# A change to a kernel

A Trainium2 kernel in raw Bass for eight cores. Each change is traced through the code before it is run; then its result is given, and at the end why.

## The inputs

From the reference program:

~~~python
D_MODEL = 1024
BATCH = 1
SEQ = 1024
DEPTH = 1
MEM_LEN = 256
MIX_WIDTH = D_MODEL
SGU_WIDTH = MIX_WIDTH // 2
SGU_GROUPS = 4
SGU_GROUP_DIM = SGU_WIDTH // SGU_GROUPS
CHUNK = 128
SB_WIDTH = MIX_WIDTH - SGU_WIDTH
SB_HEAD_DIM = 64
SB_HEADS = SB_WIDTH // SB_HEAD_DIM
Q_BLOCK = 128
XA_HEADS = 4
XA_HEAD_DIM = D_MODEL // XA_HEADS
D_FF = ((8 * D_MODEL // 3 + 127) // 128) * 128
IN_COLS = 2 * SGU_WIDTH + 3 * SB_WIDTH
EPS = 1e-6
kernel_name = "hybrid_sgu_stickbreaking_macaron_block"
_drawn_inputs = setup_inputs
def setup_inputs(seed: int = 0) -> dict:
    key = jax.random.key(seed)
    ks = iter(jax.random.split(key, 40))
    L, D, F = DEPTH, D_MODEL, D_FF
    def nrm(shape, scale):
        return jax.random.normal(next(ks), shape, jnp.float32) * scale
    def gain(shape):
        return 1.0 + nrm(shape, 0.02)
    return {
        "x": nrm((BATCH, SEQ, D), 1.0),
        "mem": nrm((BATCH, MEM_LEN, D), 1.0),
        "ffn1_pre_g": gain((L, D)),
        "ffn1_post_g": gain((L, D)),
        "ffn1_w_gate": nrm((L, D, F), D ** -0.5),
        "ffn1_w_up": nrm((L, D, F), D ** -0.5),
        "ffn1_w_down": nrm((L, F, D), F ** -0.5),
        "mix_pre_g": gain((L, D)),
        "mix_post_g": gain((L, D)),
        "w_in": nrm((L, D, IN_COLS), D ** -0.5),
        "sgu_norm_g": gain((L, SGU_GROUPS, SGU_GROUP_DIM)),
        "sgu_norm_b": nrm((L, SGU_GROUPS, SGU_GROUP_DIM), 0.02),
        "sgu_w_s": nrm((L, SGU_GROUPS, CHUNK, CHUNK), CHUNK ** -0.5),
        "sgu_b_s": 1.0 + nrm((L, SGU_GROUPS, CHUNK), 0.02),
        "sgu_out_g": gain((L, SGU_WIDTH)),
        "sb_out_g": gain((L, SB_WIDTH)),
        "w_out": nrm((L, MIX_WIDTH, D), MIX_WIDTH ** -0.5),
        "xa_pre_g": gain((L, D)),
        "xa_post_g": gain((L, D)),
        "mem_norm_g": gain((L, D)),
        "xa_w_q": nrm((L, D, XA_HEADS * XA_HEAD_DIM), D ** -0.5),
        "xa_w_kv": nrm((L, D, 2 * XA_HEADS * XA_HEAD_DIM), D ** -0.5),
        "xa_w_o": nrm((L, XA_HEADS * XA_HEAD_DIM, D), (XA_HEADS * XA_HEAD_DIM) ** -0.5),
        "ffn2_pre_g": gain((L, D)),
        "ffn2_post_g": gain((L, D)),
        "ffn2_w_gate": nrm((L, D, F), D ** -0.5),
        "ffn2_w_up": nrm((L, D, F), D ** -0.5),
        "ffn2_w_down": nrm((L, F, D), F ** -0.5),
        "final_norm_g": gain((L, D)),
    }
def setup_inputs(seed=0):
    import zlib
    import numpy as np
    out = dict(_drawn_inputs(seed))
    spreads = {}
    factors = {'ffn1_pre_g': 3.788,
     'ffn1_post_g': 5.889,
     'mix_pre_g': 3.41,
     'mix_post_g': 4.324,
     'sgu_norm_g': 8.0,
     'sgu_norm_b': 22.224,
     'sgu_b_s': 7.769,
     'sgu_out_g': 6.225,
     'sb_out_g': 5.747,
     'xa_pre_g': 5.025,
     'xa_post_g': 19.06,
     'mem_norm_g': 3.277,
     'ffn2_pre_g': 86.186,
     'ffn2_post_g': 176.425,
     'final_norm_g': 20.539}
    for name, (base, spread) in spreads.items():
        noise = np.random.default_rng([zlib.crc32(name.encode()), seed]).standard_normal(out[name].shape)
        drawn = base * np.exp(spread * noise) if base else spread * noise
        out[name] = __import__('jax').numpy.asarray(drawn.astype(out[name].dtype))
    for name, factor in factors.items():
        out[name] = (out[name] * factor).astype(out[name].dtype)
    return out
~~~

## The kernel

This version passes the check below. Parts that the changes do not touch are left out, as marked.

~~~python
from contextlib import ExitStack
import concourse.bass as bass
from concourse import mybir
ACT = mybir.ActivationFunctionType
ALU = mybir.AluOpType
AX = mybir.AxisListType
F32 = mybir.dt.float32
F32R = mybir.dt.float32r
BF16 = mybir.dt.bfloat16
CORES = 8
P = 128
BANK = 512
EPS = 1e-6
MASKED = -1e30
def build(nc, a, out):
    S, D = a["x"].shape
    M = a["mem"].shape[1]
    FF = a["ffn1_w_gate"].shape[2]
    G, CH = a["sgu_w_s"].shape[1:3]
    SW = a["sgu_out_g"].shape[1]
    GD = SW // G
    SBW = a["sb_out_g"].shape[1]
    HD = 64
    SBH = SBW // HD
    XHEADS = 4
    XHD = D // XHEADS
    NT = S // P
    OWN = NT - 1
    NK = D // P
    NM = M // P
    NF = FF // P
    CHUNKS = NF // 2
    UNITS = 2 * CHUNKS
    PAIRS = NT // 2
    SLOT = 2 * D
    HALF = S // 2
    COLS = 256
    K_GROUPS = 2 * SBW // P
    XK_BLOCKS = D // COLS
    U_COLS, VG_COLS, Q_COLS = 0, SW, 2 * SW
    K_COLS, V_COLS = 2 * SW + SBW, 2 * SW + 2 * SBW
    assert S == D == 1024 and NF % 2 == 0 and CH == P and GD == P and HALF == BANK == SW == SBW and NM == 2
# ... lines 43 to 48 stand in the diff
            return ctx.enter_context(nc.semaphore(name))
        def sems(stage, *names):
            return {n: sem(f"{stage}_{n}") for n in names}
        def sb(name, shape, dt=F32):
            return ctx.enter_context(nc.sbuf_tensor(name, shape, dt))
# ... lines 54 to 66 stand in the diff
        ring_def_r = sb("ring_def_r", [P, 3, 2, SLOT], F32R)
        ring_a_r = sb("ring_a_r", [P, 2, SLOT], F32R)
        at_resid = sb("at_resid", [P, SLOT])
        ident = sb("ident", [P, P])
        ident_bf = sb("ident_bf", [P, P], BF16)
        causal_neg = sb("causal_neg", [P, P], BF16)
        ws_t, = overlay(("ws_t", [P, G, P], F32))
        square_out = sb("square_out", [P, D], BF16)
        probs_t, = overlay(("probs_t", [P, D], F32))
# ... lines 76 to 83 stand in the diff
            ("m_hi", [P, NK, M], F32R), ("m_lo", [P, NK, M], F32R))
        ring_gh, _, ring_i = overlay(("ring_gh", [P, 2, 2, SLOT], F32), ("past_gh", [P, 2 * SLOT], F32),
                                     ("ring_i", [P, 2, SLOT], F32))
        ring_gh_r, _, ring_i_r = overlay(("ring_gh_r", [P, 2, 2, SLOT], F32R), ("past_gh_r", [P, 2 * SLOT], F32R),
# ... lines 88 to 93 stand in the diff
        ring_j, xq_row, xq_t, probs = overlay(
            ("ring_j", [P, 2, SLOT], F32), ("xq_row", [P, D], F32), ("xq_t", [P, NK, P], F32),
            ("probs", [P, XHEADS, M], F32))
        ring_j_r, own_gate, own_hid, own_hid_hi, own_hid_lo = overlay(
            ("ring_j_r", [P, 2, SLOT], F32R), ("own_gate", [P, 2, COLS], F32), ("own_hid", [P, 2, COLS], F32),
            ("own_hid_hi", [P, 2, COLS], F32R), ("own_hid_lo", [P, 2, COLS], F32R))
        y = sb("y", [P, NT, D])
        h_own = y[:, OWN, :]
        v_sb, = overlay(("v_sb", [P, NT, SBW], F32))
        ring_k, = overlay(("ring_k", [P, 2, SLOT], F32))
        ring_k_r, = overlay(("ring_k_r", [P, 2, SLOT], F32R))
        hid_ring, = overlay(("hid_ring", [P, 2, 2, S], F32))
        hid_ring_r = sb("hid_ring_r", [P, 2, 2, S], F32R)
        product_1, sum_2, sum_3 = overlay(("product_1", [P, HALF], F32), ("sum_2", [P, HALF], F32),
                                          ("sum_3", [P, HALF], F32))
        normed = sb("normed", [P, 2, D])
        projected = normed[:, 1, :]
        b12_raw, = overlay(("b12_raw", [P, 2, BANK], F32))
        gain_post = sb("gain_post", [P, D])
        gain_pre = sb("gain_pre", [P, D])
        ps = ctx.enter_context(nc.psum_tensor("ps", [P, 8, BANK], F32))
        def bank(b, n=1):
            return ps[:, b:b + n, :].rearrange("p b c -> p (b c)")
        def turn_bank(t):
            return bank(4 + 2 * (t % 2), 2)
        x_in = a["x"]
        hid_dram = nc.dram_tensor("hid_scratch", [CHUNKS, P, 2, S], F32, kind="Internal").ap()
        RIGHTS = ("b11", "b22", "t1", "t2", "t3", "t4", "b21")
        RIGHT_OF = {1: "b11", 2: "b21", 3: "b22", 4: "t4", 5: "t1", 6: "t2", 7: "t3"}
        SUM_OF = {5: 0, 6: 1, 7: 2, 3: 3}
        BANK_OF = {1: 1, 6: 1, 7: 1, 4: 1, 5: 2, 3: 2, 2: 0}
        GATHER_START = (1, 2, 5)
        products = [(1, 1)]
        for u in range(1, UNITS):
            products += [(u, 2), (u, 6), (u, 5), (u, 7)] + [(u + 1, 1)] * (u + 1 < UNITS) + [(u, 4), (u, 3)]
# ... lines 129 to 138 stand in the diff
                return block_sums[:, SUM_OF[p], :].rearrange("p (k c) -> p k c", c=P)
            k, c = {1: (0, 0), 2: (1, 0), 4: (1, 1)}[p]
            return unit_block(u, c, k)
        def unit_block(u, c, k):
            whole = unit_raw[:, u % 2, :].rearrange("p (k c) -> p k c", c=2 * P)
            return whole[:, k * NK // 2:(k + 1) * NK // 2, c * P:(c + 1) * P]
        def by_tiles(x):
            return x.rearrange("p (k c) -> p k c", c=P)
# ... lines 147 to 153 stand in the diff
        def first_bank(g, t):
            return bank(((2, 6), (2, 3))[g][t])
# ... lines 156 to 162 stand in the diff
        def t_place(p):
            return t_raw[:, (p + 1) % 2]
        FIRST = NT % GROUP
        GROUPS = [list(range(FIRST))] + [list(range(t, t + GROUP)) for t in range(FIRST, NT, GROUP)]
        PLACE = {t: (g, j) for g, tiles in enumerate(GROUPS) for j, t in enumerate(tiles)}
        def down_bank(g, j):
            return 6 - 2 * j if g == 0 else 2 * j
        def value_bank(t):
            return t % 4
        def hid_part(n, part, r=True):
            g = n // CHUNKS
            width = 2 * len(GROUPS[g]) * P
            return (hid_ring_r if r else hid_ring)[:, n % 2, part, 0:width]
        ring_mem = {"A": (ring_a[:, 0, :], ring_a_r[:, 1, :], ring_a_r[:, 0, :]),
                    "I": (ring_i[:, 0, :], ring_i_r[:, 1, :], ring_i_r[:, 0, :]),
                    "J": (ring_j[:, 0, :], ring_j_r[:, 1, :], ring_j_r[:, 0, :]),
                    "K": (ring_k[:, 0, :], ring_k_r[:, 1, :], ring_k_r[:, 0, :])}
        for j, name in enumerate("DEF"):
            ring_mem[name] = (ring_def[:, j, 0, :], ring_def_r[:, j, 1, :], ring_def_r[:, j, 0, :])
        for j, name in enumerate("GH"):
            ring_mem[name] = (ring_gh[:, j, 0, :], ring_gh_r[:, j, 1, :], ring_gh_r[:, j, 0, :])
        def block_cols(name, c0):
            w = a[name][0].rearrange("(k p) c -> p k c", p=P)
            half = NK // 2
            return lambda dst: [(dst.rearrange("p (k c) -> p k c", c=COLS)[:, i * half:(i + 1) * half, :],
                                 w[:, i * half:(i + 1) * half, c0:c0 + COLS]) for i in range(2)]
        def block_rows(name, k0, c0):
            w = a[name][0].rearrange("(k p) c -> p k c", p=P)
            return lambda dst: [(dst.rearrange("p (k c) -> p k c", c=BANK)[:, 2 * i:2 * i + 2, :],
                                 w[:, k0 + 2 * i:k0 + 2 * i + 2, c0:c0 + BANK]) for i in range(2)]
        def block_gate_up(k0, j):
            def parts(dst):
                dst = dst.rearrange("p (k g c) -> p k g c", g=2, c=COLS)
                return [(dst[:, :, i, :], a[f"ffn2_w_{n}"][0].rearrange("(k p) c -> p k c", p=P)
                         [:, k0:k0 + 4, j * COLS:(j + 1) * COLS]) for i, n in enumerate(("gate", "up"))]
            return parts
        def block_down(j):
            w = a["ffn2_w_down"][0].rearrange("(f p) c -> p f c", p=P)
            return lambda dst: [(dst[:, f * D:(f + 1) * D], w[:, 2 * j + f, :]) for f in range(2)]
        def block_first_down(i):
            w = a["ffn1_w_down"][0].rearrange("(f p) c -> p f c", p=P)
            return lambda dst: [(dst[:, f * D:(f + 1) * D], w[:, 2 * i + f, :]) for f in range(2)]
        stream = []
        def put(*blocks):
            stream.extend(blocks)
            return len(stream) - len(blocks)
        def both_halves(name, c0):
            return [block_rows(name, 4 * s, c0) for s in range(2)]
        N_FIRST_DOWN = put(*[block_first_down(i) for _ in GROUPS for i in range(CHUNKS)])
        N_V = put(*both_halves("w_in", V_COLS))
        N_K = put(*[block_cols("w_in", K_COLS + b * COLS) for b in range(SBW // COLS)])
        N_Q = put(*both_halves("w_in", Q_COLS))
        N_VG = put(*both_halves("w_in", VG_COLS))
        N_U = put(*both_halves("w_in", U_COLS))
        N_MK = [put(block_cols("xa_w_kv", 0)), put(block_cols("xa_w_kv", COLS))]
        N_MV = [put(*both_halves("xa_w_kv", D))]
        N_WO = put(*both_halves("w_out", 0), *both_halves("w_out", BANK))
        N_MK += [put(block_cols("xa_w_kv", b * COLS)) for b in range(2, XK_BLOCKS)]
        N_XQ = put(*both_halves("xa_w_q", 0), *both_halves("xa_w_q", BANK))
        N_MV.append(put(*both_halves("xa_w_kv", D + BANK)))
        N_XO = put(*both_halves("xa_w_o", 0), *both_halves("xa_w_o", BANK))
        N_GU = [put(block_gate_up(0, 0), block_gate_up(4, 0))]
        N_DOWN = []
        for j in range(CHUNKS):
            if j + 1 < CHUNKS:
                N_GU.append(put(block_gate_up(0, j + 1), block_gate_up(4, j + 1)))
            N_DOWN.append(put(block_down(j)))
        POOL_EARLY = [N_MK[1], N_MV[0], N_MV[0] + 1]
        POOL_LATE = N_DOWN[1:-1]
        POOL_SPLITS = POOL_EARLY + POOL_LATE
        places = list(("DGFEH" + "DAFE" * N_V)[:N_V] + "DA" + "FEDA" * 3 + "FEGHJK" + "DAFEGHJKDA"
                      + "FEGHIJKDA" * len(stream))
        places = places[:len(stream)]
        PREVIOUS = [max((m for m in range(n) if places[m] == places[n]), default=None) for n in range(len(stream))]
        USE = [places[:n].count(places[n]) for n in range(len(stream))]
        def ring_raw(n):
            return ring_mem[places[n]][0]
        def ring_hi(n):
            return ring_mem[places[n]][1]
        def ring_lo(n):
# ... lines 243 to 255 left out
        norm0 = sems("norm0", *PRE, "turned", "b_hi", "b_lo", "b12", "t_raw", "t_hi", "t_lo", "t_last")
# ... lines 257 to 264 left out
        mem_full = sem("mem_full")
        ffn = sems("ffn", "first_hi", "first_lo", "first", "left_hi", "left_lo", "sums", "product", "p1", "u2", "u3", "c11",
                   "c22", "c12", "gate", "hid", "stored", "hid_hi", "hid_lo", "down")
        mix = sems("mix", "v", "v_done", "k", "k_done", "q_done", "vg", "u", "bn", "stats", "rstd", "centred", "gained",
                   "vn", "mixed", "out_a", "const", "ws_raw", "masked", "ws_turned", "ws", "padded", "q_turned", "q_full")
        sb_att = sems("sb", "z", "beta", "keep", "suffix", "attn", "turned", "attn_t", "av")
        xkv = sems("xkv", "k", "k_done", "v", "v_done")
        xatt = sems("xatt", "q_done", "q_turned", "q_full", "logits", "max", "neg", "probs", "recip", "scaled", "turned",
                    "probs_t", "o", "o_hi", "o_full")
        out_rows = [sem(f"out_rows{cb}") for cb in range(2)]
        ffn2 = sems("ffn2", "half", "gate", "hid", "turned", "hid_hi", "hid_full")
        stored_out = sem("stored_out")
        block = ctx.enter_context(nc.Block())
        def last_tile_done(t):
            g, _ = PLACE[t]
            if t == GROUPS[g][-1]:
                return ring_used, (g + 1) * CHUNKS
            return ffn["down"], t - g + 1
        def value_done(t):
            return (ring_used, N_V + 2) if t == OWN else (mix["v"], t + 1)
        EARLY_KEYS = 4
        def mem_key_bank(j):
            return 7 if j < EARLY_KEYS else 6 + j % 2
        def mem_value_bank(cb, t):
            return (7, 3)[t] if cb == 0 else t
        @block.sync
        def _(sp):
            def x_tile_load(n):
                if n >= 4:
                    sp.wait_ge(norm0["normed"], n - 3)
                t = X_ORDER[n]
                sp.dma_start(x_rows[:, n % 4, :], x_in[t * P:(t + 1) * P, :]).then_inc(x_tile[n % 4], 16)
            def unit_load(u):
                if u == 2:
                    sp.wait_ge(ffn["first"], len(FIRST_PARTS))
                elif u > 2:
                    sp.wait_ge(ffn["left_lo"], NUMBER[u - 2, 4] + 1)
                    sp.wait_ge(ffn["sums"], 4 * (u - 2))
                w = a[f"ffn1_w_{('gate', 'up')[u % 2]}"][0].rearrange("(k p) c -> p k c", p=P)
                dst = unit_raw[:, u % 2, :].rearrange("p (k c) -> p k c", c=2 * P)
                for i in range(2):
                    k = slice(i * NK // 2, (i + 1) * NK // 2)
                    sp.dma_start(dst[:, k, :], w[:, k, u // 2 * 2 * P:(u // 2 + 1) * 2 * P]).then_inc(unit_full[u % 2], 16)
            def hid_store(i):
                sp.wait_ge(ffn["hid"], 4 * (i + 1))
                sp.dma_start(hid_dram[i], hid_out[:, :, :]).then_inc(ffn["stored"], 16)
            x_tile_load(0)
            sp.dma_start(gain_pre[:, :], a["ffn1_pre_g"].broadcast_to((P, D))).then_inc(norm0["gains"], 16)
            for n in range(1, 4):
                x_tile_load(n)
            unit_load(0)
            for n in range(4, NT):
                x_tile_load(n)
            unit_load(1)
            sp.dma_start(sgu_bc[:, 0, :], a["sgu_norm_g"][0].rearrange("(o g) d -> o (g d)", o=1)
                         .broadcast_to((P, SW))).then_inc(mix["const"], 16)
            sp.dma_start(sgu_bc[:, 1, :], a["sgu_norm_b"][0].rearrange("(o g) d -> o (g d)", o=1)
                         .broadcast_to((P, SW))).then_inc(mix["const"], 16)
            sp.dma_start(small[:, 0:G], a["sgu_b_s"][0].rearrange("g t -> t g"),
                         allow_slow_non_contiguous=True).then_inc(mix["const"], 16)
            for u in range(2, UNITS):
                unit_load(u)
                if u % 2 == 1:
                    hid_store(u // 2 - 1)
            def ring_load(n):
                if PREVIOUS[n] is not None:
                    sp.wait_ge(ring_used, PREVIOUS[n] + 1)
                for dst, src in stream[n](ring_raw(n)):
                    sp.dma_start(dst, src).then_inc(ring_full[places[n]], 16)
            def hid_load(n):
                g, i = divmod(n, CHUNKS)
                tiles = GROUPS[g]
                if n >= 2:
                    sp.wait_ge(ring_used, n - 1)
                src = hid_dram[i][:, :, tiles[0] * P:(tiles[-1] + 1) * P]
                sp.dma_start(hid_part(n, 0, False).rearrange("p (f t) -> p f t", f=2), src).then_inc(hid_full[n % 2], 16)
            sp.wait_ge(ffn["left_lo"], NUMBER[UNITS - 1, 4] + 1)
            sp.wait_ge(ffn["sums"], 4 * (UNITS - 1))
            ring_load(0)
            sp.wait_ge(ffn["product"], NUMBER[UNITS - 1, 2] + 1)
            hid_load(0)
            hid_load(1)
            ring_load(1)
            sp.wait_ge(ffn["product"], len(products) - LEFTS // 2)
            ring_load(2)
            sp.wait_ge(ffn["product"], len(products))
            ring_load(3)
            ring_load(4)
            hid_load(2)
            ring_load(5)
            hid_load(3)
            hid_store(CHUNKS - 1)
            hid_load(4)
            sp.wait_ge(ffn["stored"], 16 * CHUNKS)
            ring_load(6)
            for n in range(5, N_V):
                hid_load(n)
                ring_load(n + 2)
            first_g = places.index("G", N_K)
            ring_load(N_K)
            sp.wait_ge(norm1["normed"], NT - 1)
            sp.dma_start(ws_raw[:, :, :], a["sgu_w_s"][0].rearrange("g t s -> t g s")).then_inc(mix["ws_raw"], 16)
            sp.wait_ge(norm1["h"], NT)
            sp.dma_start(resid_a[:, :, :], a["mem"][0].rearrange("(t p) d -> p t d", p=P)).then_inc(mem_full, 16)
            for n in range(N_K + 1, first_g):
                ring_load(n)
            sp.wait_ge(sb_att["av"], SBH)
            for n in range(first_g, len(stream)):
                if n == places.index("I"):
                    sp.wait_ge(ring_used, N_MV[1] + 2)
                ring_load(n)
            for cb in range(2):
                at = slice(cb * BANK, (cb + 1) * BANK)
                sp.wait_ge(out_rows[cb], 1)
                sp.dma_start(out[:, at], projected[:, at]).then_inc(stored_out, 16)
            sp.wait_ge(stored_out, 32)
        CONSTANT_STEPS = 7
        own_steps = [CONSTANT_STEPS]
        def after(pool, op):
            own_steps[0] += 1
            op.then_inc(own_result, 1)
            pool.wait_ge(own_result, own_steps[0])
        def rstd_y(pool, s, t, width=D, n=None):
            pool.wait_ge(s["sum_y"], (t if n is None else n) + 1)
            after(pool, pool.tensor_scalar(sums[:, t:t + 1], sums[:, t:t + 1], 1.0 / width, EPS, ALU.mult, ALU.add))
            pool.tensor_tensor(rstd[:, t:t + 1], sums[:, t:t + 1], half_pow[:, 0:1], ALU.pow).then_inc(s["rstd_y"], 1)
        def rstd_h(pool, s, t, width=D, n=None):
            col = slice(NT + t, NT + t + 1)
            pool.wait_ge(s["sum_h"], (t if n is None else n) + 1)
            after(pool, pool.tensor_scalar(sums[:, col], sums[:, col], 1.0 / width, EPS, ALU.mult, ALU.add))
            pool.tensor_tensor(rstd[:, col], sums[:, col], half_pow[:, 0:1], ALU.pow).then_inc(s["rstd_h"], 1)
        @block.gpsimd
        def _(pool):
            pool.memset(half_pow[:, :], -0.5).then_inc(own_result, 1)
            pool.memset(ident[:, :], 0.0).then_inc(own_result, 1)
            pool.memset(ident_bf[:, :], 0.0).then_inc(own_result, 1)
            pool.memset(causal_neg[:, :], 0.0).then_inc(own_result, 1)
            pool.wait_ge(own_result, 4)
            for m in (ident, ident_bf):
                pool.affine_select(out=m[:, :], in_=m[:, :], compare_op=ALU.not_equal, fill=1.0, base=0,
                                   pattern=[[-1, P]], channel_multiplier=1).then_inc(own_result, 1)
            pool.affine_select(out=causal_neg[:, :], in_=causal_neg[:, :], compare_op=ALU.is_gt, fill=MASKED,
                               base=0, pattern=[[-1, P]], channel_multiplier=1).then_inc(own_result, 1)
            def block_sum(u, m):
                a11, a12, a21, a22 = (unit_block(u, c, k) for c in range(2) for k in range(2))
                s1, s2, s3, s4 = (by_tiles(block_sums[:, n, :]) for n in range(4))
                dst, x, z, op = ((s1, a21, a22, ALU.add), (s2, s1, a11, ALU.subtract),
                                 (s3, a11, a21, ALU.subtract), (s4, a12, s2, ALU.subtract))[m]
                if m == 0:
                    pool.wait_ge(unit_full[u % 2], 32 * (u // 2 + 1))
                if u > 1:
                    pool.wait_ge(ffn["left_lo"], NUMBER[u - 1, (5, 6, 7, 3)[m]] + 1)
                if m in (1, 3):
                    pool.wait_ge(ffn["sums"], 4 * (u - 1) + m)
                pool.tensor_tensor(dst, x, z, op).then_inc(ffn["sums"], 1)
            def x_sums(p):
                at = slice(p * P, (p + 1) * P)
                for m, name in enumerate(("t1", "t2", "t3", "t4")):
                    pool.wait_ge(norm0["t_hi"], 4 * p + m + 1)
                    pool.tensor_tensor(right(name, 1)[:, :, at], by_tiles(t_place(p)[:, m, :]),
                                       right(name, 0)[:, :, at].bitcast(F32), ALU.subtract).then_inc(norm0["t_lo"], 1)
            for n in range(4):
                rstd_h(pool, norm0, n)
            for b in range(2):
                pool.wait_ge(ffn["first_hi"], b + 1)
                pool.tensor_tensor(by_tiles(first_left(b, 1)), unit_block(0, b // 2, b % 2),
                                   by_tiles(first_left(b, 0).bitcast(F32)), ALU.subtract).then_inc(ffn["first_lo"], 1)
            for p in range(PAIRS - 1):
                for n in range(2 * p + 4, min(2 * p + 6, NT)):
# ... lines 434 to 458 left out
            pool.tensor_tensor(var, var, half_pow[:, 0:G], ALU.pow).then_inc(mix["rstd"], 1)
# ... lines 460 to 466 left out
            def own_rstd(k, col, summed, done):
# ... lines 468 to 472 left out
                pool.tensor_tensor(rstd[:, col:col + 1], both, half_pow[:, 0:1], ALU.pow).then_inc(own_norm[done], 1)
# ... lines 474 to 482 left out
        def _(act):
# ... lines 484 to 501 left out
            def x_square(n):
                act.wait_ge(x_tile[n % 4], 16 * (n // 4 + 1))
                square_sum(x_rows[:, n % 4, :], NT + n, norm0["sum_h"], n + 1)
            def x_blocks(p):
# ... lines 506 to 511 left out
                if p >= 2:
                    act.wait_ge(norm0["b_lo"], blocks_done(1))
                    act.wait_ge(norm0["t_raw"], 4 * (p - 1))
# ... lines 515 to 517 left out
                if p % 2:
# ... lines 519 to 523 left out
                    act.activation(b12_pairs(b12_split[:, 0]), b12_raw_pairs, ACT.Copy).then_inc(norm0["b_hi"], 1)
            def x_sums(p):
                at = slice(p * P, (p + 1) * P)
                for m, name in enumerate(("t1", "t2", "t3", "t4")):
                    act.wait_ge(norm0["t_raw"], 4 * p + m + 1)
                    act.activation(right(name, 0)[:, :, at], by_tiles(t_place(p)[:, m, :]), ACT.Copy)\
                       .then_inc(norm0["t_hi"], 1)
            def first_gate(part):
                g, t = FIRST_PARTS[part]
                act.wait_ge(ffn["first"], part + 1)
                act.activation(gate_act[:, :, g * 2 * P:(g + 1) * 2 * P].rearrange("p (c t) x -> p t c x", t=2)[:, t],
                               first_bank(g, t).rearrange("p (c x) -> p c x", c=2), ACT.Silu).then_inc(ffn["gate"], 1)
            def next_left_hi(q):
                u, p = products[q]
                if q >= LEFTS:
                    act.wait_ge(ffn["product"], q - LEFTS + 1)
                elif left_slot(q) == LEFTS // 2:
# ... lines 541 to 569 left out
            def gate_in_place(c, i, quarter):
                act.wait_ge(ffn[c], 2 * i)
                act.activation(gate_act[:, quarter, :], gate_act[:, quarter, :], ACT.Silu).then_inc(ffn["gate"], 1)
# ... lines 573 to 581 left out
            for q, (u, p) in enumerate(products):
                act.wait_ge(ffn["product"], q + 1)
# ... lines 584 to 595 left out
                if q + AHEAD < len(products):
                    next_left_hi(q + AHEAD)
                i = u // 2
                if u % 2 == 0:
                    if p == 6:
                        gate_in_place("c11", i, 0)
                    if p == 4:
                        gate_in_place("c22", i, 3)
                        act.wait_ge(ffn["hid"], 4 * i - 1)
                        act.activation(gate_act[:, 2, :], unit_bank(u, p), ACT.Silu).then_inc(ffn["gate"], 1)
                    if p == 3:
                        gate_in_place("c12", i, 1)
                if q == len(products) - 4:
                    next_hi(0)
                elif q == len(products) - 3:
# ... lines 611 to 613 left out
                elif q == len(products) - 2:
# ... lines 615 to 631 left out
            for n in range(N_V):
# ... lines 633 to 644 left out
                if n == 4:
                    act.wait_ge(ffn["left_lo"], len(products))
# ... lines 647 to 673 left out
            for idx in range(K_GROUPS):
# ... lines 675 to 677 left out
                act.activation(k_t[:, idx // 2, h * HALF:(h + 1) * HALF], bank(idx % 4), ACT.Copy).then_inc(mix["k_done"], 1)
# ... lines 679 to 733 left out
            def mem_values(cb, t):
                act.wait_ge(*((ring_used, N_MV[cb] + 2) if t else (xkv["v"], cb + 1)))
                act.activation(mem_v[:, t, cb * BANK:(cb + 1) * BANK], bank(mem_value_bank(cb, t)), ACT.Copy)\
                   .then_inc(xkv["v_done"], 1)
            def half_hi(s, n):
                cb = n % 2
                act.wait_ge(s["turned"], n + 1)
                act.activation(act_hi[:, cb * NK // 2:(cb + 1) * NK // 2, :],
                               bank(4 + cb).rearrange("p (k c) -> p k c", c=P), ACT.Copy).then_inc(s["x_hi"], 1)
            def own_square_y(k, cb, sem, done):
                act.wait_ge(sem, done)
                square_sum(bank(cb), Y_COL + 2 * k + cb, own_norm["sum_y"], 2 * k + cb + 1, BANK)
            def own_square_h(k, cb):
                act.wait_ge(own_norm["h"], 2 * k + cb + 1)
                square_sum(h_own[:, cb * BANK:(cb + 1) * BANK], H_COL + 2 * k + cb, own_norm["sum_h"], 2 * k + cb + 1, BANK)
# ... lines 749 to 774 left out
            for cb in range(2):
                act.wait_ge(ring_used, N_XQ + 2 * cb + 2)
                act.activation(xq_row[:, cb * BANK:(cb + 1) * BANK], bank(2 + cb), ACT.Copy, scale=rstd_n)\
# ... lines 778 to 788 left out
            for cb in range(2):
                act.wait_ge(xatt["o"], cb + 1)
                act.activation(act_hi[:, cb * NK // 2:(cb + 1) * NK // 2, :],
# ... lines 792 to 828 left out
            act.activation(projected[:, BANK:D], normed[:, 0, BANK:D], ACT.Copy,
                           scale=rstd[:, H_COL + 2 * NORM4:H_COL + 2 * NORM4 + 1]).then_inc(out_rows[1], 1)
        @block.vector
        def _(dve):
# ... lines 833 to 846 left out
            def x_normed(n):
# ... lines 848 to 850 left out
                dve.scalar_tensor_tensor(normed[:, n % 2, :], x_rows[:, n % 4, :], rstd[:, NT + n:NT + n + 1],
# ... lines 852 to 857 left out
            def x_sums(p):
# ... lines 859 to 864 left out
                dve.tensor_tensor(t1, b12_raw[:, p % 2, :], b11, ALU.subtract).then_inc(norm0["t_raw"], 1)
                dve.wait_ge(norm0["t_raw"], 4 * p + 1)
                dve.tensor_tensor(t2, b22, t1, ALU.subtract).then_inc(norm0["t_raw"], 1)
                dve.tensor_tensor(t3, b22, b12_raw[:, p % 2, :], ALU.subtract).then_inc(norm0["t_raw"], 1)
                dve.wait_ge(norm0["t_raw"], 4 * p + 2)
                dve.tensor_tensor(t4, b21, t2, ALU.subtract).then_inc(norm0["t_raw"], 1)
# ... lines 871 to 873 left out
            def x_lo_odd(p):
                x_lo_block(p, "b22", 2, X_BANKS[2 * p + 1][1])
                if p % 2:
                    dve.wait_ge(norm0["b_hi"], blocks_done(p))
                    dve.tensor_tensor(b12_pairs(b12_split[:, 1]), b12_raw_pairs, b12_pairs(b12_split[:, 0]).bitcast(F32),
# ... lines 879 to 920 left out
            QUARTER = {2: (0, "c11", product_1, "p1"), 7: (3, "c22", sum_3, "u3"), 3: (1, "c12", sum_2, "u2")}
            HID_ORDER = {2: 0, 7: 1, 4: 2, 3: 3}
            for q, (u, p) in enumerate(products):
                i, is_up = divmod(u, 2)
                if p in HID_ORDER:
                    quarter = QUARTER[p][0] if p in QUARTER else 2
                    c, t = divmod(quarter, 2)
                    hid = hid_out[:, c, t * HALF:(t + 1) * HALF]
                    gate = gate_act[:, quarter, :]
# ... lines 930 to 933 left out
                    dve.wait_ge(ffn["product"], q + 1)
                if p in QUARTER:
                    _, done, part, part_done = QUARTER[p]
                    dve.wait_ge(ffn[part_done], u)
                    total = unit_bank(u, 5 if p == 7 else p)
                    dve.tensor_tensor(hid if is_up else gate, part[:, :], total, ALU.add).then_inc(ffn[done], 1)
# ... lines 940 to 946 left out
                if q + AHEAD < len(products):
                    next_left_lo(q + AHEAD)
                if len(products) - 3 <= q < len(products) - 1:
                    next_lo(q - len(products) + 3)
                    hid_lo(q - len(products) + 3)
# ... lines 952 to 1058 left out
            def half_lo(s, n):
                cb = n % 2
                at = slice(cb * NK // 2, (cb + 1) * NK // 2)
# ... lines 1062 to 1064 left out
            def own_scaled(k, cb, weight):
                at = slice(cb * BANK, (cb + 1) * BANK)
# ... lines 1067 to 1071 left out
            def own_residual(k):
# ... lines 1073 to 1082 left out
                halves = [(cb, slice(cb * BANK, (cb + 1) * BANK)) for cb in range(2)]
# ... lines 1084 to 1105 left out
            half = NK // 2
# ... lines 1107 to 1127 left out
            for cb in range(2):
                at = slice(cb * BANK, (cb + 1) * BANK)
# ... lines 1130 to 1170 left out
            dve.tensor_scalar(projected[:, 0:BANK], normed[:, 0, 0:BANK],
# ... lines 1172 to 1176 left out
        def turn(pe, s, t):
            pe.wait_ge(s["normed"], t + 1)
            for k in range(NK):
                mm = pe.transpose(turn_bank(t)[:, k * P:(k + 1) * P], normed[:, t % 2, k * P:(k + 1) * P], ident[:, :])
            mm.then_inc(s["turned"], 1)
        def rows_part(pe, b, src_hi, src_lo, s, w_hi_, w_lo_, at):
            for k in range(4):
                kk = 4 * s + k
                mm = split3(pe, bank(b), src_hi[:, kk, at], src_lo[:, kk, at], w_hi_[:, k * BANK:(k + 1) * BANK],
                            w_lo_[:, k * BANK:(k + 1) * BANK], s == 0 and k == 0, s == 1 and k == 3)
            return mm
        def cols_group(pe, dst, n, c, src_hi, src_lo, at):
            for k in range(NK):
                w = slice(k * COLS + c * P, k * COLS + (c + 1) * P)
                mm = split3(pe, dst, ring_hi(n)[:, w], ring_lo(n)[:, w], src_hi[:, k, at], src_lo[:, k, at],
                            k == 0, k == NK - 1)
            return mm
        @block.tensor
        def _(pe):
            pe.wait_ge(own_result, CONSTANT_STEPS)
            def turn_x(n):
                pe.wait_ge(norm0["normed"], n + 1)
                if n in (4, 5, 6):
                    pe.wait_ge(norm0["t_raw"], (4, 8, 8)[n - 4])
# ... lines 1201 to 1204 left out
                for k in range(NK):
                    h, c = divmod(k, NK // 2)
# ... lines 1207 to 1209 left out
            def first_unit(part):
                g, t = FIRST_PARTS[part]
# ... lines 1212 to 1220 left out
                for c in range(2):
                    for kk in range(NK):
                        h, k = divmod(kk, NK // 2)
                        if (h, t) == (0, 1):
                            rh, rl = (b12_split[:, part, k, :] for part in range(2))
                        else:
                            rh, rl = (right(f"b{h + 1}{t + 1}", part)[:, k, at] for part in range(2))
                        lh, ll = (first_left(2 * c + h, part)[:, k * P:(k + 1) * P] for part in range(2))
                        mm = split3(pe, first_bank(g, t)[:, c * 2 * P:(c + 1) * 2 * P], lh, ll, rh, rl, kk == 0, kk == NK - 1)
# ... lines 1230 to 1240 left out
            pe.wait_ge(norm0["t_raw"], 4 * PAIRS)
            for q, (u, p) in enumerate(products):
# ... lines 1243 to 1263 left out
                for k in range(NK // 2):
                    at = slice(k * P, (k + 1) * P)
                    mm = split3(pe, unit_bank(u, p), left_hi(q)[:, at], left_lo(q)[:, at], right(RIGHT_OF[p], 0)[:, k, :],
                                right(RIGHT_OF[p], 1)[:, k, :], p in GATHER_START and k == 0,
                                k == NK // 2 - 1, p != 2)
                mm.then_inc(ffn["product"], 1)
            def split_ready(n):
                pe.wait_ge(*split_done(n))
            def turn_norm1(t):
# ... lines 1273 to 1275 left out
                for k in range(NK):
# ... lines 1277 to 1279 left out
            for n in range(N_V):
# ... lines 1281 to 1285 left out
                for j, t in enumerate(tiles):
# ... lines 1287 to 1291 left out
                    for h in range(2):
                        for f in range(2):
                            at = slice(f * D + h * BANK, f * D + (h + 1) * BANK)
# ... lines 1295 to 1319 left out
            for idx in range(K_GROUPS):
# ... lines 1321 to 1328 left out
                mm = cols_group(pe, bank(idx % 4), N_K + b, n // 2, x_hi, x_lo, slice(h * HALF, (h + 1) * HALF))
# ... lines 1330 to 1356 left out
            def scores(n):
# ... lines 1358 to 1367 left out
                for c in range(0, S, BANK):
                    pe.matmul(z[:, c:c + BANK], q[:, n // 2, :], k_t[:, n // 2, c:c + BANK], start=True, stop=c + BANK < S)
# ... lines 1370 to 1427 left out
            def turn_half(s, n):
                cb = n % 2
                pe.wait_ge(s["normed"], n + 1)
                for k in range(NK // 2):
                    at = slice(cb * BANK + k * P, cb * BANK + (k + 1) * P)
# ... lines 1433 to 1451 left out
            for cb in range(2):
                pe.wait_ge(xatt["q_done"], cb + 1)
                for k in range(BANK // P):
                    at = slice(cb * BANK + k * P, cb * BANK + (k + 1) * P)
                    mm = pe.transpose(bank(4 + cb)[:, k * P:(k + 1) * P], xq_row[:, at], ident[:, :])
                mm.then_inc(xatt["q_turned"], 1)
            pe.wait_ge(xkv["k_done"], NK)
            for cb in range(2):
                pe.wait_ge(xatt["q_full"], cb + 1)
                for h in (2 * cb, 2 * cb + 1):
                    for c in range(2):
                        mm = pe.matmul(bank(6, 2)[:, h * M:(h + 1) * M], xq_t[:, 2 * h + c, :], mem_k[:, 2 * h + c, :],
                                       start=c == 0, stop=c == 1)
                mm.then_inc(xatt["logits"], 1)
            pe.wait_ge(own_norm["scaled"], 2 * NORM2 + 2)
            mem_values(1, 0)
            for cb in range(2):
                for h in (2 * cb, 2 * cb + 1):
                    pe.wait_ge(xatt["scaled"], h + 1)
                    for m in range(NM):
                        at = slice((h % 2 * NM + m) * P, (h % 2 * NM + m + 1) * P)
                        mm = pe.transpose(bank(4 + cb)[:, at], probs[:, h, m * P:(m + 1) * P], ident[:, :])
                mm.then_inc(xatt["turned"], 1)
            mem_values(1, 1)
            for cb in range(2):
                pe.wait_ge(xatt["probs_t"], cb + 1)
                pe.wait_ge(xkv["v_done"], NM * (cb + 1))
                for k in range(cb * NK // 2, (cb + 1) * NK // 2):
                    h = k // (NK // XHEADS)
                    for m in range(NM):
                        mm = pe.matmul(bank(2, 2)[:, k * P:(k + 1) * P], mem_v[:, m, k * P:(k + 1) * P],
                                       probs_t[:, (h * NM + m) * P:(h * NM + m + 1) * P], start=m == 0, stop=m == NM - 1)
                mm.then_inc(xatt["o"], 1)
            for cb in range(2):
                own_rows(cb, N_XO + 2 * cb, act_hi, act_lo, whole, xatt["o_full"])
            turn_half(own_norm, 2 * NORM3)
            turn_half(own_norm, 2 * NORM3 + 1)
            def own_gate_up(j, s):
                n = N_GU[j] + s
                split_ready(n)
                if j == 0:
                    pe.wait_ge(own_norm["x_full"], 2 * NORM3 + s + 1)
                if s == 0 and j >= 2:
                    pe.wait_ge(ffn2["hid"], j - 1)
                rows_part(pe, 2 + j % 2, act_hi, act_lo, s, ring_hi(n), ring_lo(n), whole).then_inc(ring_used, 1)
            def own_down(j, halves=(0, 1)):
                n = N_DOWN[j]
                split_ready(n)
                pe.wait_ge(ffn2["hid_full"], j + 1)
                for cb in halves:
                    for f in range(2):
                        at = slice(f * D + cb * BANK, f * D + (cb + 1) * BANK)
                        tokens = slice(f * P, (f + 1) * P)
                        mm = split3(pe, bank(cb), own_hid_hi[:, j % 2, tokens], own_hid_lo[:, j % 2, tokens],
                                    ring_hi(n)[:, at], ring_lo(n)[:, at], j == 0 and f == 0, j == CHUNKS - 1 and f == 1)
                    if cb == 0 and j == CHUNKS - 1:
                        mm.then_inc(ffn2["half"], 1)
                if cb == 1:
                    mm.then_inc(ring_used, 1)
            def turn_hidden(j):
                pe.wait_ge(ffn2["hid"], j + 1)
                if j >= 2:
                    pe.wait_ge(ffn2["hid_full"], j - 1)
                for f in range(2):
                    at = slice(f * P, (f + 1) * P)
                    mm = pe.transpose(bank(4 + j % 2)[:, at], own_hid[:, j % 2, at], ident[:, :])
                mm.then_inc(ffn2["turned"], 1)
            for s in range(2):
                own_gate_up(0, s)
            for j in range(CHUNKS - 1):
                own_gate_up(j + 1, 0)
                turn_hidden(j)
                own_gate_up(j + 1, 1)
                if j + 2 < CHUNKS:
                    own_down(j)
            own_down(CHUNKS - 2, (0,))
            turn_hidden(CHUNKS - 1)
            own_down(CHUNKS - 2, (1,))
            own_down(CHUNKS - 1)
_INS = ["x", "mem", "ffn1_pre_g", "ffn1_post_g", "ffn1_w_gate", "ffn1_w_up", "ffn1_w_down", "mix_pre_g",
        "mix_post_g", "w_in", "sgu_norm_g", "sgu_norm_b", "sgu_w_s", "sgu_b_s", "sgu_out_g", "sb_out_g", "w_out",
        "xa_pre_g", "xa_post_g", "mem_norm_g", "xa_w_q", "xa_w_kv", "xa_w_o", "ffn2_pre_g", "ffn2_post_g",
        "ffn2_w_gate", "ffn2_w_up", "ffn2_w_down", "final_norm_g"]
def kernel(**inputs):
    import numpy as _np
# ... lines 1537 to 1543 stand in the diff
        if name == "x":
            v = v[0]
        arrays[f"in_{name}"] = v
        args[name] = nc.dram_tensor(f"in_{name}", v.shape, _mybir.dt.from_np(v.dtype), kind="ExternalInput").ap()
    tokens, width = arrays["in_x"].shape
    rows = tokens // CORES
    out = nc.dram_tensor("out_0", (rows, width), _mybir.dt.float32, kind="ExternalOutput").ap()
    build(nc, args, out)
    in_maps = []
    for c in range(CORES):
        seen = (c + 1) * rows
        x = _np.zeros((tokens, width), arrays["in_x"].dtype)
        x[tokens - seen:] = arrays["in_x"][:seen]
        in_maps.append({**arrays, "in_x": x})
    r = _run(nc, in_maps, core_ids=list(range(CORES)))
    return _np.concatenate([r.results[c]["out_0"] for c in range(CORES)], axis=0)[None]
~~~

## The check

Each version is built for the chip and then run in the instruction-level simulator with its race detector on. The run must end, and the outputs must be finite and agree with the reference within bounds. A version can fail by a data race, a semaphore race, a deadlock, NaN or inf, wrong values, a read of memory that it has not written, or a refusal by the build. The simulator fills memory that was never written with NaN and refuses most reads of bytes that still belong to an earlier tile.

## Change 1, to the kernel above

~~~diff
--- before.py
+++ after.py
@@ -43,6 +43,10 @@
     own = slice(OWN * P, S)
     LEFTS, AHEAD = 8, 5
     GROUP = 3
+    RIGHT_STEP = ((0, 4, 8, 12, 2, 6, 10), (0, 4, 8, 12, 14, 16, 24))
+    LEFT_STEP = ((0, 2, 4, 6, 8, 10, 12, 14), (0, 4, 8, 12, 2, 6, 16, 24))
+    LINE = 16
+    RIGHT_PAD, LEFT_PAD = 14 * 2 * LINE, 2 * LEFTS * 2 * LINE
     ctx = ExitStack()
     with ctx:
         def sem(name):
@@ -54,13 +58,12 @@
         def overlay(*tensors):
             with ExitStack() as place:
                 return [place.enter_context(nc.sbuf_tensor(n, shape, dt)) for n, shape, dt in tensors]
-        half_pow = sb("half_pow", [P, 8])
         unit_raw, left_ring, gate_act, hid_out, block_sums = overlay(
-            ("unit_raw", [P, 2, SLOT], F32), ("left_ring", [P, LEFTS, 2, BANK], F32R), ("gate_act", [P, 4, HALF], F32),
+            ("unit_raw", [P, 2, SLOT], F32), ("left_ring", [P, 2 * LEFTS * BANK + LEFT_PAD], F32R), ("gate_act", [P, 4, HALF], F32),
             ("hid_out", [P, 2, S], F32), ("block_sums", [P, 4, BANK], F32))
-        b12_split, _, x_rows, _, _, t_raw = overlay(
+        b12_split, _, x_rows, _, _, _, t_raw = overlay(
             ("b12_split", [P, 2, NK // 2, 2 * P], F32R), ("past_b12", [P, SLOT], F32), ("x_rows", [P, 4, D], F32),
-            ("at_f", [P, 2, SLOT], F32), ("at_gate", [P, 4, HALF], F32), ("t_raw", [P, 2, 4, BANK], F32))
+            ("at_f", [P, 2, SLOT], F32), ("past_left", [P, LEFT_PAD], F32), ("at_gate", [P, 4, HALF], F32), ("t_raw", [P, 2, 4, BANK], F32))
         ring_def, ring_a, resid_a = overlay(
             ("ring_def", [P, 3, 2, SLOT], F32), ("ring_a", [P, 2, SLOT], F32), ("resid_a", [P, 2, D], F32))
         _, mem_v = overlay(("at_mem_v", [P, 4, 2, SLOT], F32), ("mem_v", [P, NM, D], F32))
@@ -76,8 +79,9 @@
         sgu_bc = sb("sgu_bc", [P, 2, SW])
         sums = sb("sums", [P, 4 * NT])
         rstd = sb("rstd", [P, 4 * NT])
+        half_pow = sb("half_pow", [P, 8])
         small = sb("small", [P, 96])
-        rights, = overlay(("rights", [P, 7, 2, NK // 2, HALF], F32R))
+        rights, = overlay(("rights", [P, 14 * SLOT + RIGHT_PAD], F32R))
         beta, keep, suffix, attn_t, mem_k, act_hi, act_lo, m_hi, m_lo = overlay(
             ("beta", [P, 3, S], F32), ("keep", [P, 2, S], F32), ("suffix", [P, S], F32), ("attn_t", [P, 2, S], F32),
             ("mem_k", [P, NK, M], F32), ("act_hi", [P, NK, P], F32R), ("act_lo", [P, NK, P], F32R),
@@ -88,6 +92,7 @@
                                          ("ring_i_r", [P, 2, SLOT], F32R))
         x_hi = sb("x_hi", [P, NK, S], F32R)
         x_lo = sb("x_lo", [P, NK, S], F32R)
+        sb("past_x", [P, RIGHT_PAD])
         k_t, u_row, vg_row, q_row, q_even, q_odd, ws_raw = overlay(
             ("k_t", [P, SBW // P, S], F32), ("u_row", [P, SW], F32), ("vg_row", [P, SW], F32), ("q_row", [P, SBW], F32),
             ("q_even", [P, SBW // P, P], F32), ("q_odd", [P, SBW // P, P], F32), ("ws_raw", [P, G, P], F32))
@@ -129,10 +134,13 @@
         NUMBER = {p: q for q, p in enumerate(products)}
         def left_slot(q):
             return (q + LEFTS // 2 - len(products)) % LEFTS
+        def left_place(slot, part):
+            at = (2 * slot + part) * (BANK + 2 * LINE) + LEFT_STEP[part][slot]
+            return left_ring[:, at:at + BANK]
         def left_hi(q):
-            return left_ring[:, left_slot(q), 0, :]
+            return left_place(left_slot(q), 0)
         def left_lo(q):
-            return left_ring[:, left_slot(q), 1, :]
+            return left_place(left_slot(q), 1)
         def left_raw(q):
             u, p = products[q]
             if p in SUM_OF:
@@ -147,7 +155,9 @@
         def unit_bank(u, p):
             return bank(3 * ((u + 1) % 2) + BANK_OF[p])
         def right(name, part):
-            return rights[:, RIGHTS.index(name), part, :, :]
+            n = RIGHTS.index(name)
+            at = (2 * n + part) * (SLOT + 2 * LINE) + RIGHT_STEP[part][n]
+            return rights[:, at:at + SLOT].rearrange("p (k c) -> p k c", c=HALF)
         X_ORDER = [t for p in range(PAIRS) for t in (p, p + PAIRS)]
         X_BANKS = ((0, 1), (2, 3), (4, 5), (6, 7), (0, 1), (3, 7), (4, 5), (3, 6))
         FIRST_PARTS = [(g, t) for g in range(PAIRS // 2) for t in ((1, 0) if g == 0 else (0, 1))]
@@ -156,7 +166,7 @@
         def blocks_done(p):
             return 3 * (p + 1) + (p + 1) // 2
         def first_left(b, part):
-            return left_ring[:, LEFTS // 2 + b, part, :]
+            return left_place(LEFTS // 2 + b, part)
         def b12_pairs(x):
             return x.rearrange("p k (j c) -> p j k c", c=P)
         b12_raw_pairs = b12_raw[:, :, :].rearrange("p j (k c) -> p j k c", c=P)
@@ -1537,7 +1547,7 @@
     import concourse.bacc as _bacc
     from concourse import mybir as _mybir
     from concourse.bass_utils import run_bass_kernel_spmd as _run
-    nc = _bacc.Bacc("TRN2", target_bir_lowering=False, num_devices=CORES)
+    nc = _bacc.Bacc("TRN2", target_bir_lowering=False, num_devices=CORES, dynamic_dma_scratch_size=8192)
     arrays, args = {}, {}
     for name in _INS:
         v = _np.ascontiguousarray(inputs[name])
~~~

### Trace

1. The hunks in order.
   - New constants: `RIGHT_STEP`, `LEFT_STEP`, `LINE = 16`, `RIGHT_PAD` = 448 elements, `LEFT_PAD` = 512 elements.
   - `half_pow` leaves the start of SBUF. `left_ring` becomes flat, [P, 8192 + 512] F32R. The second overlay gains `past_left` of 512 elements.
   - `half_pow` is now allocated after `rstd`. `rights` becomes flat, [P, 14 * 2048 + 448].
   - `past_x` of 448 elements follows `x_lo`.
   - `left_hi` and `left_lo` go through `left_place`.
   - `right` uses padded offsets.
   - `first_left` goes through `left_place`.
   - The builder call gets `dynamic_dma_scratch_size=8192`.
   - No semaphore, wait or PSUM bank is altered.

2. Do the new `right` slices stay inside `rights`? The pitch is 2048 + 32 = 2080. The first, n=0 part 0, is 0..2048. A middle one, n=3 part 0, starts at 6·2080 + 12 = 12492 and ends at 14540; part 1 starts at 7·2080 + 16 = 14576, so there is no overlap. The last, n=6 part 1, starts at 13·2080 + 24 = 27064 and ends at 29112, below 29120. Each slice is 2048 contiguous elements, split as k=4 by 512, the same shape as before. Starts are multiples of 4 bytes, which meets the element-size alignment the Trainium skill's SBUF page asks for. This closes.

3. Do the `left_place` slices stay inside `left_ring` and apart? The pitch is 512 + 32 = 544. Slot 0 part 0 is 0..512, and part 1 is 544..1056. Slot 3 part 0 starts at 6·544 + 6 = 3270 and ends at 3782. Slot 3 part 1 starts at 7·544 + 12 = 3820 and ends at 4332. Slot 4 part 0 starts at 8·544 + 8 = 4360. Slot 7 part 1 starts at 15·544 + 24 = 8184 and ends at 8696, below 8704. Within the ring the slots are disjoint.

4. Where do the overlays now lie? `overlay` leaves its `ExitStack` at the return, so the next allocation starts at the same base; the `at_…` fillers rely on that. With `half_pow` gone, call the base 0 and count bytes per partition.
   - First overlay: `unit_raw` 0..16384, `left_ring` 16384..51200, `gate_act` 51200..59392, `hid_out` 59392..67584, `block_sums` 67584..75776.
   - Second: `x_rows` 16384..32768, `at_f` to 49152, `past_left` to 51200, `at_gate` to 59392, `t_raw` 59392..75776. This agrees with the first.
   - Third, unchanged: `ring_def` 0..49152, `ring_a` 49152..65536, `resid_a` 65536..73728.
   The ring overlay received no matching filler, so the relation between left slots and ring places has moved.

5. Does a ring load now reach a left slot that is still to be read? `ring_mem` gives D, E and F raw halves at 0, 16384 and 32768, each 8192 bytes. F raw is thus 32768..40960, counted from the start of `left_ring` 16384..24576. Previously eight slots of 4096 bytes put slots 0–3 at 0..16384 and slots 4–7 from 16384 on, so F met only slots 4–7. Now slot 3 part 1 is elements 3820..4332, or bytes 15280..17328 of the ring. Its last 944 bytes lie in F raw.

6. Which product uses slot 3, and when is F loaded? `left_slot(q)` is `(q + LEFTS // 2 - len(products)) % LEFTS`. For q = len−4 it is 0; for q = len−1 it is 3. The final product therefore reads `left_lo` from slot 3. The places begin "DGFEH", so `ring_load(2)` goes to F. Its gate is
   `sp.wait_ge(ffn["product"], len(products) - LEFTS // 2)`,
   a count of len−4: products 0..len−5 are complete, which are the last users of slots 4–7. PE has yet to read slots 0–3 at that count. `PREVIOUS[2]` is `None`, because F appears for the first time, so `ring_load` adds no wait.

7. Could another wait on the SP queue order it? Before it stand `left_lo` at `NUMBER[UNITS - 1, 4] + 1`, `sums` at `4 * (UNITS - 1)`, `product` at `NUMBER[UNITS - 1, 2] + 1`, `hid_load(0)`, `hid_load(1)` and `ring_load(1)`. The product list ends each unit with 4, then 3, so (UNITS−1, 4) is q = len−2; that `left_lo` wait counts len−1 and does not cover the final entry. The wait for all products, `sp.wait_ge(ffn["product"], len(products))`, comes after `ring_load(2)` and guards only `ring_load(3)` onward. Nothing on SP covers the final product's read.

8. Does the other side wait for the load? The final product's matmuls read `left_lo(q)[:, at]` with `at` up to 512; the last 236 elements are the overlapped ones. DVE writes that slot through `next_left_lo(q + AHEAD)` at q = len−6. PE's waits before the matmul are among the left-out lines 1243 to 1263, but a product that waited for `ring_full` of F would be irrelevant to protecting its own weights: the load would already have replaced them. The DMA write of `ffn1_w_down` block 2 and the PE read are thus unordered, or ordered with the wrong data. The printed SP gate leaves them unordered.

9. Does the upper end of the first overlay add more? `ring_def_r` takes 49152 bytes, `ring_a_r` 16384 and `at_resid` 8192, ending at 73728. `ident` is next, 73728..74240; `ident_bf` ends at 74496, `causal_neg` at 74752, and `square_out` at 76800. `block_sums` and `t_raw` now run to 75776, 2048 bytes past `at_resid`. Those 2048 bytes are `t_raw[:, 1, 3, :]` and `block_sums[:, 3, :]`.

10. Are those bytes live together? `t_place(p)` is `t_raw[:, (p + 1) % 2]`, so p=0 and p=2 put t4 over `ident`, `ident_bf`, `causal_neg` and the first half of `square_out`. DVE writes t4, while PE transposes still use `ident[:, :]`; `turn_x(4)` even waits for `t_raw` 4, which places its read after the clobber. Pool writes s4 there for the block sums as well. The constants are set once, at the top of the Pool block, and later transposes read `ident`. The values would therefore be wrong even without the first overlap. The exact DVE order around tiles 2 and 3 is in left-out lines.

11. Remaining places. `half_pow` is still written by the first Pool memset under its own name, and lies beyond 75776 behind `square_out`, `sgu_bc`, `sums` and `rstd`. `past_x` adds 1792 bytes while the DMA scratch setting is reduced to 8192 bytes; the full total cannot be formed from the printed lines, and nothing there suggests a refusal. The operands keep their engines, dtypes and memories.

12. Two faults stand: the F load unordered against the final product's read of slot 3 low, and the block-sum and t4 bytes over `ident`. The second damages values on every schedule, but a cross-engine overlap that nothing orders is of the kind a race detector reports during the run, before any output is compared. A data race is the expected first failure, with wrong values as the alternative.

Verdict before the run: it fails with a data race (chance of passing: 3 in 100).

### Result

The version failed with a data race.

~~~text
RaceCondition: Single-core race (core 0)
WRITE(t_raw) without proper synchronization with prior op WRITE(square_out) which is Activation instruction #19, but this WRITE is only synchronized with Activation instructions through #17.
Prior Instruction I-1033 : ACT Activation wait:S[norm0_sum_h]>=5 out=[dt.bfloat16@square_out_set:[[1024, 128], [1, 1024]], dt.float32@sums_set+13:[[32, 128], [1, 1]]] in=[dt.float32@x_rows_set+1024:[[4096, 128], [1, 1024]], 0, 1, 0] func=ActivationFunctionType.Square  update:S[norm0_sum_h]++1
Current Instruction I-2521 : DVE TensorTensor wait:S[norm0_t_raw]>=2 out=[dt.float32@t_raw_set+3584:[[4096, 128], [1, 512]]] in=[dt.float32@ps_set+512:[[4096, 128], [1, 512]], dt.float32@t_raw_set+2560:[[4096, 128], [1, 512]]] op=AluOpType.subtract  update:S[norm0_t_raw]++1
~~~

## Trying a fix

Steps 9 and 10 found it: `t_raw_set+3584` is t4 for p=0 (`norm0_t_raw`>=2), crossing `square_out`, written by I-1033 for n=5. Step 5's slot 3 under F is also mended. Half of `LEFT_PAD` before D and half before A restores both.

~~~diff
--- before.py
+++ after.py
@@ -65,8 +65,12 @@
             ("b12_split", [P, 2, NK // 2, 2 * P], F32R), ("past_b12", [P, SLOT], F32), ("x_rows", [P, 4, D], F32),
             ("at_f", [P, 2, SLOT], F32), ("past_left", [P, LEFT_PAD], F32), ("at_gate", [P, 4, HALF], F32), ("t_raw", [P, 2, 4, BANK], F32))
-        ring_def, ring_a, resid_a = overlay(
-            ("ring_def", [P, 3, 2, SLOT], F32), ("ring_a", [P, 2, SLOT], F32), ("resid_a", [P, 2, D], F32))
-        _, mem_v = overlay(("at_mem_v", [P, 4, 2, SLOT], F32), ("mem_v", [P, NM, D], F32))
+        _, ring_def, _, ring_a, resid_a = overlay(
+            ("pad_def", [P, LEFT_PAD // 2], F32), ("ring_def", [P, 3, 2, SLOT], F32),
+            ("pad_a", [P, LEFT_PAD // 2], F32), ("ring_a", [P, 2, SLOT], F32), ("resid_a", [P, 2, D], F32))
+        _, _, mem_v = overlay(("at_mem_v", [P, 4, 2, SLOT], F32), ("pad_mem_v", [P, LEFT_PAD], F32),
+                              ("mem_v", [P, NM, D], F32))
+        sb("pad_def_r", [P, LEFT_PAD // 2])
         ring_def_r = sb("ring_def_r", [P, 3, 2, SLOT], F32R)
+        sb("pad_a_r", [P, LEFT_PAD // 2])
         ring_a_r = sb("ring_a_r", [P, 2, SLOT], F32R)
         at_resid = sb("at_resid", [P, SLOT])
~~~

`at_resid` now ends at 75776, so `ident` and `square_out` lie clear. F starts at 33792, past slot 3's end at 33712; A again matches `gate_act` and `hid_out`, and `mem_v` matches `resid_a`. D's high half reaches 1024 bytes of slot 0, likely dead when `next_hi(0)` writes. The tensors total 216480 bytes, within 229376 less 8192. Waits in left-out lines remain the risk. Chance of passing: 88 in 100.

The patched version passed the check.

The pass bears out that the fillers clear the reported overlap; that they clear F's overlap with slot 3 rests on the offsets, since no run reported it. The patched version was not run on a chip. No run tested one filler without the others. It cures the faults by placement and moves no wait, so F's load still overlaps the last four products. It gives up 2048 bytes per partition. "likely dead" rested on the left-out body of `next_hi`; by the printed loop, slot 0's last product is counted before that call. The passing run reported no other fault.

## Why change 1 failed

Two tensors that share bytes need an order between their accesses, and a resident buffer that no wait separates from an overlay must start past the end of every overlay list that begins beneath it. Before the change the filler `at_resid` ended at the same byte as `t_raw` and `block_sums`, and that protected the constants and `square_out`.

The second fault has its own rule: an early load may reach only slots whose last reads its wait counts. The wait for `len(products) - LEFTS // 2` frees slots 4 to 7. It was enough while slots 0 to 3 ended exactly where F began.

A chip would be harmed too. By the code, t4 lies over `ident`, and `turn_x(4)` waits for `t_raw` 4 before transposing; a late Square write could also corrupt t4 (not run).

The trace in hindsight. The verdict was right. Steps 9 and 10 decided it, although step 12 sums the fault up only as bytes "over `ident`".

Step 2 is false in one number: "14576" should be 14572, since 7·2080 = 14560 and `RIGHT_STEP[1][3]` is 12; the slices stay disjoint. Step 11 is wrong that the full total cannot be formed from the printed lines: the printed allocations add up to 214432 bytes for change 1, which is 216480 less the 2048 bytes of the patch.

Steps 8 and 10 leaned on left-out PE and DVE lines. The result settles that DVE's t4 is unordered with ACT's Square. The F load fault of steps 5 to 8 was never reported by a run; the patched version removes it by moving F past the end of slot 3.

To carry over. When a tensor inside an overlay grows, add up in bytes where every overlay list and the separately allocated tensors beneath it end, and check that the next resident buffer still starts past them all. Check also that each early load's wait covers the slots that have shifted into its range.
